# A change to a kernel

A Trainium2 kernel in Tile for eight cores. Each change is traced through the code before it is run; then its result is given, and at the end why.

## The inputs

From the reference program:

~~~python
D_MODEL = 1024
BATCH = 1
SEQ = 512
DEPTH = 1
DEC_BATCH = 1
DEC_SEQ = 1024
PAST_LEN = 128
HEAD_DIM = 64
ATTN_HEADS = 8
ATTN_WIDTH = ATTN_HEADS * HEAD_DIM
DILATION_PATTERNS = ((128, 1), (512, 4), (2048, 16))
ATTN_BLOCK = 64
ROPE_THETA = 10000.0
GLA_HEADS = 4
GLA_DK = 64
GLA_DV = 128
GLA_KW = GLA_HEADS * GLA_DK
GLA_VW = GLA_HEADS * GLA_DV
GLA_GATE_RANK = 16
GLA_TAU = 16.0
GLA_CHUNK = 64
MIX_WIDTH = ATTN_WIDTH + GLA_VW
D_FF = -(-8 * D_MODEL // (3 * 256)) * 256
EPS = 1e-6
MASK_VALUE = -1e30
SPLIT_SIZES = (ATTN_WIDTH, ATTN_WIDTH, ATTN_WIDTH, GLA_KW, GLA_KW, GLA_VW, GLA_VW, GLA_GATE_RANK, GLA_GATE_RANK)
IN_COLS = sum(SPLIT_SIZES)
kernel_name = "hybrid_dilated_attn_gla_encoder"
_drawn_inputs = setup_float32
def setup_float32(seed: int = 0) -> dict:
    key = jax.random.key(0)
    ks = jax.random.split(key, 16)
    f32 = jnp.float32
    nrm = lambda k, shape, scale: jax.random.normal(k, shape, f32) * scale
    return {
        "x_prompt": nrm(ks[0], (BATCH, SEQ, D_MODEL), 1.0),
        "x_sample": nrm(ks[1], (DEC_BATCH, DEC_SEQ, D_MODEL), 1.0),
        "norm1_g": 1.0 + nrm(ks[2], (DEPTH, D_MODEL), 0.02),
        "w_in": nrm(ks[3], (DEPTH, D_MODEL, IN_COLS), D_MODEL ** -0.5),
        "gate_up_fwd": nrm(ks[4], (DEPTH, GLA_GATE_RANK, GLA_KW), GLA_GATE_RANK ** -0.5),
        "gate_bias_fwd": nrm(ks[5], (DEPTH, GLA_KW), 0.1),
        "gate_up_bwd": nrm(ks[6], (DEPTH, GLA_GATE_RANK, GLA_KW), GLA_GATE_RANK ** -0.5),
        "gate_bias_bwd": nrm(ks[7], (DEPTH, GLA_KW), 0.1),
        "gla_norm_g": 1.0 + nrm(ks[8], (DEPTH, GLA_VW), 0.02),
        "w_out": nrm(ks[9], (DEPTH, MIX_WIDTH, D_MODEL), MIX_WIDTH ** -0.5),
        "norm2_g": 1.0 + nrm(ks[10], (DEPTH, D_MODEL), 0.02),
        "w_gate": nrm(ks[11], (DEPTH, D_MODEL, D_FF), D_MODEL ** -0.5),
        "w_up": nrm(ks[12], (DEPTH, D_MODEL, D_FF), D_MODEL ** -0.5),
        "w_down": nrm(ks[13], (DEPTH, D_FF, D_MODEL), D_FF ** -0.5),
        "final_norm_g": 1.0 + nrm(ks[14], (D_MODEL,), 0.02),
    }
def setup_float32(seed=0):
    import zlib
    import numpy as np
    out = dict(_drawn_inputs(seed))
    spreads = {}
    factors = {'norm1_g': 3.055,
     'gate_bias_fwd': 3.949,
     'gate_bias_bwd': 4.168,
     'gla_norm_g': 6.898,
     'norm2_g': 4.208,
     'final_norm_g': 2.873}
    for name, (base, spread) in spreads.items():
        noise = np.random.default_rng([zlib.crc32(name.encode()), seed]).standard_normal(out[name].shape)
        drawn = base * np.exp(spread * noise) if base else spread * noise
        out[name] = jnp.asarray(drawn.astype(out[name].dtype))
    for name, factor in factors.items():
        out[name] = (out[name] * factor).astype(out[name].dtype)
    return out
def setup_inputs():
    return {k: jnp.asarray(v).astype(jnp.bfloat16) for k, v in setup_float32(0).items()}
~~~

## The kernel

This version passes the check below. Parts that the changes do not touch are left out, as marked.

~~~python
import numpy as np
import concourse.bass as bass
from concourse import mybir
BF = mybir.dt.bfloat16
F32 = mybir.dt.float32
AF = mybir.ActivationFunctionType
OP = mybir.AluOpType
AX = mybir.AxisListType
EPS = 1e-6
NEG = -1e30
def input_shard_spec():
    return {}
def _tables():
    import ml_dtypes
    eye = np.eye(128, dtype=np.float32)
    s = np.arange(128)[:, None]
    c = np.arange(128)[None, :]
    rot = np.zeros((128, 128), np.float32)
    for base in (0, 64):
        for i in range(32):
            rot[base + i + 32, base + i] = -1.0
            rot[base + i, base + i + 32] = 1.0
    w = np.arange(256)[None, :] - 64
    b1 = np.where(np.abs(w - s) <= 64, 0.0, NEG)
    b4 = np.zeros((2, 128, 256))
    for h in range(2):
        j = 128 * h + np.arange(128)[:, None]
        jj = np.arange(256)[None, :]
        m = (np.abs(j - jj) <= 64).astype(int) + ((j - jj) % 4 == 0).astype(int)
        b4[h] = np.where(m == 0, NEG, np.log(np.maximum(m, 1)))
    b4 = b4.transpose(1, 0, 2).reshape(128, 512)
    const = np.concatenate([eye, rot, b1, b4], 1).astype(ml_dtypes.bfloat16)
    tri = []
    for d in range(2):
        causal = (s < c) if d else (s <= c)
        t64 = ((s // 64) == (c // 64)) & causal
        t32 = ((s // 32) == (c // 32)) & causal
        tri.append(np.concatenate([t64, t32[:, 0:64]], 1))
    tri = np.stack(tri).astype(ml_dtypes.bfloat16)
    inv = 10000.0 ** (-np.arange(0, 64, 2, dtype=np.float32) / 64)
    rope = []
    for r in range(8):
        pos = np.concatenate([64 * r + np.arange(64), 64 * (15 - r) + np.arange(64),
                              32 * r + np.arange(32), 32 * (15 - r) + np.arange(32)])
        ang = pos[None, :].astype(np.float32) * np.tile(inv, 4)[:, None]
        rope.append(np.concatenate([np.cos(ang), np.sin(ang)], 1))
    return const, tri, np.stack(rope).astype(ml_dtypes.bfloat16)
def kernel(tc, ins, outs):
    nc = tc.nc
    const_np, tri_np, rope_np = _tables()
    t_const = nc.inline_tensor(const_np, name="t_const")
    t_tri = nc.inline_tensor(tri_np, name="t_tri")
    t_rope = nc.inline_tensor(rope_np, name="t_rope")
    pid = nc.partition_id()
    dr = pid % 2
    xp, xs = ins["x_prompt"][0], ins["x_sample"][0]
    w_in = ins["w_in"][0].rearrange("(k p) c -> p k c", p=128)
    grp = [list(range(8))]
    from contextlib import ExitStack
    es = ExitStack()
    with es:
        wt = es.enter_context(tc.sbuf_pool(name="wt", bufs=1))
        ps = es.enter_context(tc.psum_pool(name="ps", bufs=2))
        bp = es.enter_context(tc.sbuf_pool(name="bp", bufs=1))
        def bank(tag):
            return ps.tile([128, 512], F32, tag=tag, name=tag)
        W0, G0, X0, D0 = 0, 18432, 63488, 113664
        def at_(shape, dt, off, name):
            return wt.tile(shape, dt, offset=off, name=name)
        sendQ = at_([64, 8, 576], BF, W0, "sendQ")
        sendGV = at_([128, 8, 576], BF, W0 + 9216, "sendGV")
        wout = at_([128, 8, 1024], BF, W0, "wout")
        wg = [at_([128, 2816], BF, G0 + 5632 * k, f"wg{k}") for k in range(8)]
        wi = {}
        off = X0
        for n, wd, c0 in (("q", 512, 0), ("k", 512, 512), ("v", 512, 1024), ("vg", 512, 2048), ("og", 512, 2560),
                          ("qg", 256, 1536), ("kg", 256, 1792)):
# ... lines 78 to 80 left out
        wr = at_([128, 8, 64], BF, off, "wr")
        wu = [at_([128, 2816], BF, X0 + 5632 * k, f"wu{k}") for k in range(8)]
        og = at_([128, 4, 192], F32, X0 + 45056, "og")
        osq = at_([128, 4, 192], BF, X0 + 48128, "osq")
        qT = at_([65, 1536], BF, D0, "qT")
        kT = at_([65, 1536], BF, D0 + 3072, "kT")
        vaT = at_([64, 1536], BF, D0 + 6144, "vaT")
        Vn = at_([128, 12, 128], BF, D0 + 9216, "Vn")
        Vc = at_([128, 12, 128], BF, D0 + 12288, "Vc")
        recvQ = at_([64, 8, 576], BF, D0 + 15360, "recvQ")
        st = at_([128, 32, 128], BF, D0 + 15360, "st")
        recvGV = at_([128, 8, 576], BF, D0 + 24576, "recvGV")
        la = at_([128, 4, 192], F32, D0 + 33792, "la")
        zm = at_([128, 4, 192], F32, D0 + 36864, "zm")
        cum = at_([128, 4, 192], F32, D0 + 39936, "cum")
        junk = at_([128, 1024], BF, D0 + 43008, "junk")
        junk2 = at_([64, 1024], BF, D0 + 6144, "junk2")
        kn = at_([128, 8, 128], BF, D0 + 33792, "kn")
        vgn = at_([128, 8, 128], BF, D0 + 35840, "vgn")
        knp = at_([64, 8, 128], BF, D0 + 37888, "knp")
        vgp = at_([64, 8, 128], BF, D0 + 39936, "vgp")
        wdn = [at_([128, 2, 1024], BF, D0 + 4096 * k, f"wdn{k}") for k in range(11)]
        csa = bp.tile([128, 256], BF, name="csa")
        csb = bp.tile([128, 768], BF, name="csb")
        ident, rot = csa[:, 0:128], csa[:, 128:256]
        b1, b4 = csb[:, 0:256], csb[:, 256:768]
        tri = bp.tile([128, 192], BF, name="tri")
        rope = bp.tile([128, 2, 192], BF, name="rope")
        gr = bp.tile([28, 128], BF, name="gr")
        gv = bp.tile([128, 28], F32, name="gv")
        g1, g2, gfin, gg = gv[:, 0:8], gv[:, 8:16], gv[:, 16:24], gv[:, 24:28]
        xo0 = bp.tile([128, 1024], BF, name="xo0")
        xo1 = bp.tile([64, 1024], BF, name="xo1")
        xnT = bp.tile([128, 8, 192], BF, name="xnT")
        smask = bp.tile([128, 4, 192], BF, name="smask")
        ones = bp.tile([128, 128], BF, name="ones")
        mhalf = bp.tile([128, 1], F32, name="mhalf")
        epst = bp.tile([128, 1], F32, name="epst")
        wr32 = bp.tile([128, 8, 32], BF, name="wr32")
        rT = bp.tile([65, 192], BF, name="rT")
        upz = bp.tile([65, 4, 128], BF, name="upz")
        sendD = bp.tile([128, 8, 4], F32, name="sendD")
        recvD = bp.tile([128, 8, 4], F32, name="recvD")
        stT = bp.tile([128, 8, 128], F32, name="stT")
        sog = bp.tile([128, 4, 192], BF, name="sog")
        recvA = bp.tile([64, 8, 192], BF, name="recvA")
        recvG = bp.tile([128, 8, 192], BF, name="recvG")
        sendA = at_([64, 8, 192], BF, D0 + 41984, "sendA")
        sendG = bp.tile([128, 8, 192], BF, name="sendG")
        rg = bp.tile([128, 4, 192], F32, name="rg")
        osg = bp.tile([128, 4, 192], BF, name="osg")
        mixG = bp.tile([128, 4, 192], BF, name="mixG")
        nc.scalar.preload_act_table_set("natural_log_exp_and_others")
        nc.sync.dma_start(xo0[0:64, :], xs[bass.ds(pid * 64, 64), :])
        nc.sync.dma_start(xo0[64:128, :], xs[bass.ds(960 - pid * 64, 64), :])
        nc.sync.dma_start(xo1[0:32, :], xp[bass.ds(pid * 32, 32), :])
        nc.sync.dma_start(xo1[32:64, :], xp[bass.ds(480 - pid * 32, 32), :])
        nc.sync.dma_start(csa[:], t_const[:, 0:256])
        nc.sync.dma_start(gr[0:8, :], ins["norm1_g"][0].rearrange("(k p) -> k p", p=128))
        def load_wi(n, i):
            t, c = wi[n, i]
            return nc.sync.dma_start(t[:], w_in[:, :, c:c + 256])
        def after(dma, behind):
            tc.add_manual_dep(dma.ins, behind.ins.name, mybir.DependencyInfo(mybir.DependencyClass.Sync, mybir.DependencyReason.DATA),
                              reason="load behind the exchange")
        nc.vector.memset(ones[:], 1.0)
        nc.vector.memset(mhalf[:], -0.5)
        nc.vector.memset(epst[:], EPS)
        nc.vector.memset(upz[:], 0.0)
        nc.vector.memset(wr[:], 0.0)
        nc.gpsimd.memset(rT[64:65, :], 1.0)
        nc.sync.dma_start(wr32[:], w_in[:, :, 3072:3104])
        load_wi("q", 0)
        for i, d in enumerate(("fwd", "bwd")):
            nc.sync.dma_start(upz[32 * i:32 * i + 16, :, 64 * i:64 * i + 64],
                              ins["gate_up_" + d][0].rearrange("r (h k) -> r h k", h=4))
            nc.sync.dma_start(upz[64:65, :, 64 * i:64 * i + 64], ins["gate_bias_" + d][0:1].rearrange("o (h k) -> o h k", h=4))
        load_wi("q", 1)
        nc.sync.dma_start(rope[:].rearrange("p a t -> p (a t)"), t_rope[bass.ds(pid, 1)].rearrange("o p c -> p (o c)"))
        for n, i in (("k", 0), ("k", 1), ("v", 0), ("v", 1), ("qg", 0), ("kg", 0), ("vg", 0), ("vg", 1)):
            load_wi(n, i)
        nc.sync.dma_start(csb[:], t_const[:, 256:1024])
        nc.sync.dma_start(tri[:], t_tri[bass.ds(dr, 1)].rearrange("o p c -> p (o c)"))
        for i, (n, k) in enumerate((("norm2_g", 8), ("final_norm_g", 8), ("gla_norm_g", 4))):
            v = ins[n] if n == "final_norm_g" else ins[n][0]
            nc.sync.dma_start(gr[8 * i + 8:8 * i + 8 + k, :], v.rearrange("(k p) -> k p", p=128))
        load_wi("og", 0)
        load_wi("og", 1)
        def load_wg(k):
            return nc.sync.dma_start(wg[k][:], ins["w_gate"][0][k * 128:(k + 1) * 128, :])
        def load_wu(k):
            return nc.sync.dma_start(wu[k][:], ins["w_up"][0][k * 128:(k + 1) * 128, :])
        nc.gpsimd.memset(smask[:], 1.0)
        nc.gpsimd.memset(smask[:, :, 0:128:64], 0.0)
        nc.gpsimd.memset(smask[:, :, 128:192:32], 0.0)
        nc.gpsimd.memset(kT[64:65, :], 1.0)
        nc.gpsimd.memset(Vn[:, :, 64:128], 1.0)
        nc.gpsimd.memset(Vc[:, :, 64:128], 1.0)
        nc.gpsimd.memset(sendGV[0:64, 1:8:2, 0:384], 0.0)
        nc.gpsimd.memset(sendGV[64:128, 0:8:2, 0:384], 0.0)
        nc.gpsimd.memset(sendD[:], 0.0)
        with tc.sbuf_pool(name="rot", bufs=2) as rp:
            rr = rp.tile([128, 4], F32, tag="rr", name="rr", bufs=1)
            nc.scalar.activation(junk[:], xo0[:], AF.Square, scale=1.0 / 32, accum_out=rr[:, 0:1])
            nc.vector.scalar_tensor_tensor(junk2[:], xo1[:], 1.0 / 1024, xo1[:], op0=OP.mult, op1=OP.mult, accum_out=rr[0:64, 1:2])
            dg0 = rp.tile([128, 128], BF, tag="dg0", name="dg0", bufs=1)
            dg1 = rp.tile([64, 64], BF, tag="dg1", name="dg1", bufs=1)
            for i, (dg, n) in enumerate(((dg0, 128), (dg1, 64))):
                rs = rr[0:n, 2 + i:3 + i]
                nc.vector.tensor_scalar(rs, rr[0:n, i:i + 1], EPS, None, op0=OP.add)
                nc.gpsimd.tensor_tensor(rs, rs, mhalf[0:n], op=OP.pow)
                nc.vector.tensor_scalar(dg[:], ident[0:n, 0:n], rs, None, op0=OP.mult)
            for i in range(8):
                pw = bank("o")
                for j in range(4):
                    nc.tensor.matmul(pw[:, j * 128:(j + 1) * 128], lhsT=ones[:], rhs=ones[:], start=j == 0, stop=j == 3, skip_group_check=True)
            pg_ = ps.tile([128, 1024], BF, tag="tr", name="pg_")
            nc.tensor.transpose(pg_[:, 0:8], gr[0:8, :], ident[0:8, 0:8])
            nc.vector.tensor_copy(gv[:, 0:8], pg_[:, 0:8])
            nc.vector.tensor_copy(wr[:, :, 0:16], wr32[:, :, 0:16])
            nc.vector.tensor_copy(wr[:, :, 32:48], wr32[:, :, 16:32])
            for kp in range(4):
                pt = bank("tr" if kp % 2 == 0 else "mm")
                for e in range(2):
                    k = kp * 2 + e
                    for xo, n, dg, c in ((xo0, 128, dg0, 0), (xo1, 64, dg1, 128)):
                        nc.tensor.matmul(pt[:, e * 192 + c:e * 192 + c + n], lhsT=xo[0:n, k * 128:(k + 1) * 128], rhs=dg[:],
                                         start=e == 0 and c == 0, stop=e == 1 and c > 0, skip_group_check=True)
                if kp % 2 == 0:
                    for e in range(2):
                        k = kp * 2 + e
                        nc.scalar.activation(xnT[:, k, :], pt[:, e * 192:(e + 1) * 192], AF.Copy, scale=g1[:, k:k + 1])
                else:
                    nc.vector.tensor_tensor(xnT[:, kp * 2:kp * 2 + 2, :], pt[:, 0:384].rearrange("p (e t) -> p e t", e=2),
                                            g1[:, kp * 2:kp * 2 + 2].unsqueeze(2).to_broadcast([128, 2, 192]), op=OP.mult)
            def proj(n, i, tag="mm"):
                p = bank(tag)
                for e in range(2):
                    for k in range(8):
                        nc.tensor.matmul(p[:, e * 192:(e + 1) * 192], lhsT=wi[n, i][0][:, k, e * 128:(e + 1) * 128],
                                         rhs=xnT[:, k, :], start=k == 0, stop=k == 7)
                return p[:, 0:384].rearrange("p (e t) -> p e t", e=2)
# ... lines 223 to 247 left out
            for col, n in ((0, "q"), (192, "k"), (384, "v")):
                for jp in range(2):
                    pv = proj(n, jp)
                    if n != "v":
                        qc = rp.tile([128, 384], BF, tag="qc", name="qc")
                        qs = rp.tile([128, 384], BF, tag="qs", name="qs")
# ... lines 254 to 266 left out
            with tc.collective(replica_groups=grp, shared_outs=[recvQ[:]], sems=1) as cc:
                iq = cc.remote_dma_broadcast_einops(recvQ[:], sendQ[:], remote_sem=cc.sems[0], rearrange="R p S f -> S p R f")
                cc.wait_inc(cc.sems[0], iq, acquire=[recvQ[:]])
            for k in range(2):
                after(load_wg(k), cc.last_trigger)
            REV = ((slice(127, None, -1), 0, 128), (slice(191, 127, -1), 128, 64))
# ... lines 273 to 287 left out
            with tc.collective(replica_groups=grp, shared_outs=[recvGV[:], recvD[:]], sems=2) as cc:
                i0 = cc.remote_dma_broadcast_einops(recvD[:], sendD[:], remote_sem=cc.sems[0], rearrange="R p S f -> S p R f")
                i1 = cc.remote_dma_broadcast_einops(recvGV[:], sendGV[:], remote_sem=cc.sems[1], rearrange="R p S f -> S p R f")
                cc.wait_inc(cc.sems[0], i0, acquire=[recvD[:]])
                cc.wait_inc(cc.sems[1], i1, acquire=[recvGV[:]])
            wo_src = ins["w_out"][0].rearrange("(k p) c -> p k c", p=128)
            for k in range(2, 8):
# ... lines 295 to 299 left out
            pg2 = ps.tile([128, 1024], BF, tag="tr", name="pg2")
            nc.tensor.transpose(pg2[:, 0:28], gr[:], ident[0:28, 0:28])
            nc.vector.tensor_copy(gv[:, 8:28], pg2[:, 8:28])
            for jp in range(2):
                pv = proj("og", jp)
                sge = rp.tile([128, 384], F32, tag="row", name="sge")
                sgm = rp.tile([128, 384], F32, tag="sgm", name="sgm", bufs=1)
# ... lines 307 to 321 left out
            for g in range(3):
                t0 = g * 512
                pv = ps.tile([128, 1024], BF, tag="tr", name="pv")
# ... lines 325 to 332 left out
            Q = lambda r, a, b: recvGV[:, r, a:b]
            for dst, dstp, col, eng in ((kn, knp, 192, 0), (vgn, vgp, 384, 1)):
                pk = ps.tile([128, 1024], BF, tag="tr", name="pk")
# ... lines 336 to 341 left out
                pk = ps.tile([128, 1024], BF, tag="tr", name="pk")
# ... lines 343 to 348 left out
            atp = rp.tile([64, 8, 64], BF, tag="atp", name="atp", bufs=1)
            at = rp.tile([128, 8, 128], BF, tag="at", name="at", bufs=1)
# ... lines 351 to 364 left out
            pkvs = {}
            def state_step(seq, n):
                kk, vv, wd, dc, so = (knp, vgp, 32, 2, 0) if seq == 0 else (kn, vgn, 64, 0, 16)
                if n % 4 == 0:
# ... lines 369 to 390 left out
            for n in range(15):
                state_step(0, n)
                state_step(1, n)
            po = bank("mm")
            for r in range(8):
                nc.tensor.matmul(po[:, r * 64:(r + 1) * 64], lhsT=vgp[:, r, :], rhs=atp[:, r, :],
                                 start=r == 0, stop=False, skip_group_check=True)
            for n in range(1, 16):
                r, par = (n, 0) if n < 8 else (15 - n, 1)
                nc.tensor.matmul(po[:, r * 64 + 32 * par:r * 64 + 32 * par + 32], lhsT=st[:, n, :],
                                 rhs=Q(r, 128 + 32 * par, 160 + 32 * par), start=False, stop=n == 15, skip_group_check=True)
            nc.scalar.activation(sendG[:, :, 128:192], po[:].rearrange("p (r t) -> p r t", r=8), AF.Copy)
            poa, pob = bank("mm"), bank("mm")
            for r in range(8):
                po = poa if r < 4 else pob
                nc.tensor.matmul(po[:, (r % 4) * 128:(r % 4 + 1) * 128], lhsT=vgn[:, r, :], rhs=at[:, r, :],
                                 start=r % 4 == 0, stop=False, skip_group_check=True)
            for n in range(1, 16):
                r, par = (n, 0) if n < 8 else (15 - n, 1)
                po = poa if r < 4 else pob
                c = (r % 4) * 128 + 64 * par
                nc.tensor.matmul(po[:, c:c + 64], lhsT=st[:, 16 + n, :], rhs=Q(r, 64 * par, 64 * par + 64),
                                 start=False, stop=n in (11, 15), skip_group_check=True)
            for hf, po in ((1, pob), (0, poa)):
                nc.scalar.activation(sendG[:, 4 * hf:4 * hf + 4, 0:128], po[:].rearrange("p (r t) -> p r t", r=4), AF.Copy)
            attention(nc, bank, rp, 512, 1024, qT, kT, Vn, Vc, ident, b1, b4, sendA)
            pw = bank("mm")
            for j in range(12):
                nc.tensor.matmul(pw[:, 0:384], lhsT=ones[:], rhs=sendG[:, 0:2, :], start=True, stop=True)
            with tc.collective(replica_groups=grp, shared_outs=[recvG[:], recvA[:]], sems=2) as cc:
                ig = cc.remote_dma_broadcast_einops(recvG[:], sendG[:], remote_sem=cc.sems[0], rearrange="R p S f -> S p R f")
                ia = cc.remote_dma_broadcast_einops(recvA[:], sendA[:], remote_sem=cc.sems[1], rearrange="R p S f -> S p R f")
                cc.wait_inc(cc.sems[0], ig, acquire=[recvG[:]])
                cc.wait_inc(cc.sems[1], ia, acquire=[recvA[:]])
            for k in range(4, 8):
                after(load_wu(k), cc.last_trigger)
            wd_src = ins["w_down"][0].rearrange("(k p) c -> p k c", p=128)
            for k in range(11):
                after(nc.sync.dma_start(wdn[k][:], wd_src[:, 2 * k:2 * k + 2, :]), cc.last_trigger)
            for jp in range(2):
                js = slice(jp * 2, jp * 2 + 2)
                nc.vector.tensor_tensor(og[:, js, 0:128], recvG[:, 4 * jp:4 * jp + 4:2, 0:128], recvG[:, 4 * jp + 1:4 * jp + 4:2, 127::-1], op=OP.add)
                nc.vector.tensor_tensor(og[:, js, 128:192], recvG[:, 4 * jp:4 * jp + 4:2, 128:192], recvG[:, 4 * jp + 1:4 * jp + 4:2, 191:127:-1],
                                        op=OP.add)
                nc.scalar.activation(osq[:, js, :], og[:, js, :], AF.Square)
                p = bank("tr")
                nc.tensor.matmul(p[:, 0:384], lhsT=ones[:], rhs=osq[:, js, :], start=True, stop=True)
                rgv = rg[:, js, :]
                nc.scalar.activation(rgv, p[:, 0:384].rearrange("p (e t) -> p e t", e=2), AF.Ln, bias=epst[:], scale=1.0 / 128)
                nc.scalar.activation(rgv, rgv, AF.Exp, scale=-0.5)
                nc.gpsimd.tensor_tensor(osg[:, js, :], og[:, js, :], sog[:, js, :], op=OP.mult)
                nc.vector.tensor_tensor(mixG[:, js, :], osg[:, js, :], rg[:, js, :], op=OP.mult)
        with tc.sbuf_pool(name="sb", bufs=1) as sb, tc.sbuf_pool(name="sr", bufs=3) as sr:
            mixA = sb.tile([128, 4, 192], BF, name="mixA")
            nc.vector.tensor_copy(mixA[0:64], recvA[:, 0:8:2, :])
            nc.vector.tensor_copy(mixA[64:128], recvA[:, 1:8:2, :])
            hT = sb.tile([128, 8, 192], F32, name="hT")
            hsq = at_([128, 8, 192], BF, X0 + 45056, "hsq")
            hg = sb.tile([128, 8, 192], BF, name="hg")
            hn = sb.tile([128, 8, 192], BF, name="hn")
            pss = bank("o")
            for mp in range(4):
                p = bank("mm" if mp % 2 == 0 else "s")
                for e in range(2):
                    m = mp * 2 + e
                    c = e * 192
                    nc.tensor.matmul(p[:, c:c + 128], lhsT=xo0[:, m * 128:(m + 1) * 128], rhs=ident, start=e == 0, stop=False,
                                     skip_group_check=True)
                    nc.tensor.matmul(p[:, c + 128:c + 192], lhsT=xo1[:, m * 128:(m + 1) * 128], rhs=ident[0:64, 0:64], start=False,
                                     stop=False, skip_group_check=True)
                    for k in (4, 5, 6, 7, 0, 1, 2, 3):
                        rhs = mixA[:, k, :] if k < 4 else mixG[:, k - 4, :]
                        nc.tensor.matmul(p[:, c:c + 192], lhsT=wout[:, k, m * 128:(m + 1) * 128], rhs=rhs,
                                         start=False, stop=k == 3, skip_group_check=True)
                pv = p[:, 0:384].rearrange("p (e t) -> p e t", e=2)
                nc.scalar.activation(hsq[:, mp * 2:mp * 2 + 2, :], pv, AF.Square)
                nc.vector.tensor_tensor(hg[:, mp * 2:mp * 2 + 2, :], pv, g2[:, mp * 2:mp * 2 + 2].unsqueeze(2).to_broadcast([128, 2, 192]),
                                        op=OP.mult)
                nc.vector.tensor_copy(hT[:, mp * 2:mp * 2 + 2, :], pv)
                for e in range(2):
                    m = mp * 2 + e
                    nc.tensor.matmul(pss[:, 0:192], lhsT=ones[:], rhs=hsq[:, m, :], start=m == 0, stop=m == 7)
            for i in range(3):
                pw = bank("tr")
                for j in range(4):
                    nc.tensor.matmul(pw[:, j * 128:(j + 1) * 128], lhsT=ones[:], rhs=hsq[:, 7, 0:128], start=j == 0, stop=j == 3, skip_group_check=True)
            r2 = sb.tile([128, 192], F32, name="r2")
            nc.scalar.activation(r2[:], pss[:, 0:192], AF.Ln, bias=epst[:], scale=1.0 / 1024)
            nc.scalar.activation(r2[:], r2[:], AF.Exp, scale=-0.5)
            dums = sb.tile([1, 1], F32, name="dums")
            nc.scalar.activation(dums[:], r2[0:1, 0:1], AF.Silu)
            for k in range(0, 8, 2):
                nc.vector.tensor_tensor(hn[:, k:k + 2, :], hg[:, k:k + 2, :], r2[:].unsqueeze(1).to_broadcast([128, 2, 192]), op=OP.mult)
            act = at_([128, 22, 192], BF, W0, "act")
            for m in range(22):
                p = bank("mm" if m % 2 == 0 else "s")
                for e, w in ((0, wg), (1, wu)):
                    for k in range(8):
                        nc.tensor.matmul(p[:, e * 192:(e + 1) * 192], lhsT=w[k][:, m * 128:(m + 1) * 128], rhs=hn[:, k, :],
                                         start=k == 0, stop=k == 7)
                sg = sr.tile([128, 192], F32, tag="sg", name="sg")
                nc.scalar.activation(sg[:], p[:, 0:192], AF.Silu)
                nc.vector.tensor_tensor(act[:, m, :], sg[:], p[:, 192:384], op=OP.mult)
            yT = at_([128, 8, 192], F32, X0 + 12288, "yT")
            ysq = at_([128, 8, 192], BF, X0 + 18432, "ysq")
            yg = at_([128, 8, 192], BF, X0 + 21504, "yg")
            pst = bank("o")
            pst2 = bank("o")
            yn0 = at_([128, 1024], F32, X0, "yn0")
            yn1 = at_([64, 1024], F32, X0 + 4096, "yn1")
            for m in range(8):
                p = bank("mm" if m % 2 == 0 else "s")
                for k in range(22):
                    nc.tensor.matmul(p[:, 0:192], lhsT=wdn[k // 2][:, k % 2, m * 128:(m + 1) * 128], rhs=act[:, k, :], start=k == 0, stop=k == 21)
                nc.vector.tensor_tensor(yT[:, m, :], p[:, 0:192], hT[:, m, :], op=OP.add)
                nc.scalar.activation(ysq[:, m, :], yT[:, m, :], AF.Square)
                nc.vector.tensor_scalar(yg[:, m, :], yT[:, m, :], gfin[:, m:m + 1], None, op0=OP.mult)
                nc.tensor.matmul(pst[:, 0:1], lhsT=ysq[:, m, 0:128], rhs=ones[:, 0:1], start=m == 0, stop=m == 7)
                nc.tensor.matmul(pst2[0:64, 0:1], lhsT=ysq[:, m, 128:192], rhs=ones[:, 0:1], start=m == 0, stop=m == 7)
                pt = ps.tile([128, 1024], BF, tag="tr", name="pt")
                nc.tensor.transpose(pt[:, 0:128], yg[:, m, 0:128], ident)
                nc.tensor.transpose(pt[0:64, 128:256], yg[:, m, 128:192], ident)
                nc.scalar.activation(yn0[:, m * 128:(m + 1) * 128], pt[:, 0:128], AF.Copy)
                nc.scalar.activation(yn1[:, m * 128:(m + 1) * 128], pt[0:64, 128:256], AF.Copy)
            rf = sb.tile([128, 2], F32, name="rf")
            for c, pp, n in ((0, pst, 128), (1, pst2, 64)):
                nc.vector.tensor_scalar(rf[0:n, c:c + 1], pp[0:n, 0:1], 1.0 / 1024, EPS, op0=OP.mult, op1=OP.add)
                nc.gpsimd.tensor_tensor(rf[0:n, c:c + 1], rf[0:n, c:c + 1], mhalf[0:n], op=OP.pow)
            f0 = at_([128, 1024], BF, X0 + 8192, "f0")
            f1 = at_([64, 1024], BF, X0 + 10240, "f1")
            nc.vector.tensor_scalar(f0[:], yn0[:], rf[:, 0:1], None, op0=OP.mult)
            nc.vector.tensor_scalar(f1[:], yn1[:], rf[0:64, 1:2], None, op0=OP.mult)
            a0 = at_([128, 8, 1024], BF, G0, "a0")
            a1 = at_([64, 8, 1024], BF, G0 + 16384, "a1")
            with tc.collective(replica_groups=grp, shared_outs=[a0[:], a1[:]], sems=2) as cc:
                i0 = cc.remote_dma_broadcast_einops(a0[:], f0[:], remote_sem=cc.sems[0], repeat="R p f -> S p R f")
                i1 = cc.remote_dma_broadcast_einops(a1[:], f1[:], remote_sem=cc.sems[1], repeat="R p f -> S p R f")
                cc.wait_inc(cc.sems[0], i0, acquire=[a0[:]])
                cc.wait_inc(cc.sems[1], i1, acquire=[a1[:]])
            op_, os_ = outs[0][0], outs[1][0]
            nc.sync.dma_start(os_[0:512].rearrange("(r p) f -> p r f", p=64), a0[0:64])
            nc.sync.dma_start(os_[512:1024].rearrange("(r p) f -> p r f", p=64), a0[64:128, ::-1, :])
            nc.sync.dma_start(op_[0:256].rearrange("(r p) f -> p r f", p=32), a1[0:32])
            nc.sync.dma_start(op_[256:512].rearrange("(r p) f -> p r f", p=32), a1[32:64, ::-1, :])
def attention(nc, bank, rp, off, S, qT, kT, Vn, Vc, ident, b1, b4, sendA):
    T = S // 128
    H = S // 512
    t0 = off // 128
    def window(i):
        lo, hi = max(0, 128 * i - 64), min(S, 128 * i + 192)
        return lo, hi, lo - (128 * i - 64)
    def scores(rows, st, mv):
        for pair in range(T // 2):
            p = bank("s")
            nc.tensor.matmul(p[:], lhsT=ident, rhs=b1.unsqueeze(1).to_broadcast([128, 2, 256]), start=True, stop=False,
                             skip_group_check=True)
            cells = []
            for e in range(2):
                i = pair * 2 + e
                lo, hi, c0 = window(i)
                nc.tensor.matmul(p[:, 256 * e + c0:256 * e + c0 + hi - lo], lhsT=st[0:rows, off + 128 * i:off + 128 * (i + 1)],
                                 rhs=mv[0:rows, off + lo:off + hi], start=False, stop=e == 1, skip_group_check=True)
                cells.append((i, 256 * e + c0, lo, hi))
            yield 0, pair, p, cells
        if H == 1:
            p = bank("s")
            nc.tensor.matmul(p[:], lhsT=ident, rhs=b4[:, 0:128].unsqueeze(1).to_broadcast([128, 4, 128]), start=True, stop=False,
                             skip_group_check=True)
            for r in range(4):
                nc.tensor.matmul(p[:, 128 * r:128 * (r + 1)], lhsT=st[0:rows, off + r:off + S:4], rhs=mv[0:rows, off + r:off + S:4],
                                 start=False, stop=r == 3, skip_group_check=True)
            yield 1, 0, p, None
        else:
            for r in range(4):
                p = bank("s")
                nc.tensor.matmul(p[:], lhsT=ident, rhs=b4, start=True, stop=False, skip_group_check=True)
                for h in range(2):
                    nc.tensor.matmul(p[:, 256 * h:256 * (h + 1)], lhsT=st[0:rows, off + 512 * h + r:off + 512 * (h + 1):4],
                                     rhs=mv[0:rows, off + r:off + S:4], start=False, stop=h == 1, skip_group_check=True)
                yield 2, r, p, None
    nm = rp.tile([128, 16], BF, tag="nm", name="nm")
    for kind, idx, p, cells in scores(64, qT, kT):
        if kind == 0:
            i0 = idx * 2
            if i0 == 0 or i0 + 2 == T:
                for i, c, lo, hi in cells:
                    nc.vector.tensor_reduce(nm[:, i:i + 1], p[:, c:c + hi - lo], AX.X, OP.max, negate=True)
            else:
                nc.vector.tensor_reduce(nm[:, i0:i0 + 2], p[:].rearrange("p (e w) -> p e w", e=2), AX.X, OP.max, negate=True)
        elif kind == 1:
            nc.vector.tensor_reduce(nm[:, T:T + 4], p[:].rearrange("p (e w) -> p e w", e=4), AX.X, OP.max, negate=True)
        else:
            nc.vector.tensor_reduce(nm[:, T + 2 * idx:T + 2 * idx + 2], p[:].rearrange("p (e w) -> p e w", e=2), AX.X, OP.max,
                                    negate=True)
    for c in range(H):
        pa, pb = bank("s"), bank("s")
        for e in range(4):
            nc.tensor.matmul(pa[64:65, 128 * e:128 * (e + 1)], lhsT=nm[:, 4 * c + e:4 * c + e + 1], rhs=ident,
                             start=e == 0, stop=e == 3, skip_group_check=True)
        for r in range(4):
            col = T + (r if H == 1 else 2 * r + c)
            nc.tensor.matmul(pb[64:65, r:512:4], lhsT=nm[:, col:col + 1], rhs=ident, start=r == 0, stop=r == 3, skip_group_check=True)
        row = rp.tile([65, 512], F32, tag="row", name="row")
        nc.scalar.activation(row[64:65, :], pa[64:65, :], mybir.ActivationFunctionType.Copy)
        nc.vector.tensor_tensor(qT[64:65, off + 512 * c:off + 512 * (c + 1)], row[64:65, :], pb[64:65, :], op=OP.min)
    O = [bank("o") for _ in range(H)]
    begun = [False] * H
    def pv(c, out_sl, lhsT, rhs):
        nc.tensor.matmul(O[c][:, out_sl], lhsT=lhsT, rhs=rhs, start=not begun[c], stop=False, skip_group_check=True)
        begun[c] = True
    for kind, idx, p, cells in scores(65, kT, qT):
        PT = rp.tile([128, 512], BF, tag="PT", name="PT", bufs=3)
# ... lines 603 to 616 left out
    for c in range(H):
        rs_ = rp.tile([65, 512], F32, tag="row", name="rsum")
        rs = rs_[0:64, :]
        nc.scalar.activation(rs, O[c][64:128, :], mybir.ActivationFunctionType.Ln)
        nc.scalar.activation(rs, rs, mybir.ActivationFunctionType.Exp, scale=-1.0)
# ... lines 622 to 632 left out
~~~

## The check

Each version is built for the chip and then run in the instruction-level simulator with its race detector on. The run must end, and the outputs must be finite and agree with the reference within bounds. A version can fail by a data race, a semaphore race, a deadlock, NaN or inf, wrong values, a read of memory that it has not written, or a refusal by the build. The simulator fills memory that was never written with NaN and refuses most reads of bytes that still belong to an earlier tile. Tile gives a tile its slot at its first write; tiles of one tag take their slots in the order in which the code first writes them, while other ready work may be reordered; a deadlock over slots is found when the kernel is built. The race detector takes semaphore waits and drains, with what follows from them, as order. Queue order serves between TensorE's matmuls and transposes, except in the row-tile case below; on another engine it does not order a compute instruction's write after an earlier compute instruction's read, whatever the distance. It also counts as data races, when nothing orders them, two engines on one PSUM bank and 32-partition quadrant, reads included; two matmuls from different row tiles of one tiling mode into one bank and quadrant; and two Pool instructions in which different Q7 cores both read or both write the same 16 partitions, the cores being counted from each operand's start partition. A wait on an engine's compute instruction covers its earlier compute instructions. Most reads of SBUF or PSUM bytes last written under another tensor's name are refused, padding included.

## Change 1, to the kernel above

~~~diff
--- before.py
+++ after.py
@@ -1,6 +1,8 @@
 import numpy as np
 import concourse.bass as bass
 from concourse import mybir
+from concourse.libnrt import (TRN2_NUM_CORES_PER_NODE, PhysicalAddress, get_dma_mask_from_physical,
+                              logical_to_physical_core_id)
 BF = mybir.dt.bfloat16
 F32 = mybir.dt.float32
 AF = mybir.ActivationFunctionType
@@ -10,6 +12,15 @@
 NEG = -1e30
 def input_shard_spec():
     return {}
+def _route(arm):
+    rank = arm.logical % 8
+    dst = logical_to_physical_core_id(arm.logical - rank, arm.node_id_4, trn_type="TRN2")
+    assert dst // 8 == arm.pa.phys // 8
+    return rank, PhysicalAddress.from_phys(dst), get_dma_mask_from_physical(arm.pa.phys, dst)
+def _arrivals(arm):
+    base = arm.logical - arm.logical % 8
+    phys = [logical_to_physical_core_id(base + r, arm.node_id_4, trn_type="TRN2") for r in range(8)]
+    return sum(bin(get_dma_mask_from_physical(p, phys[0])).count("1") for p in phys)
 def _tables():
     import ml_dtypes
     eye = np.eye(128, dtype=np.float32)
@@ -29,7 +40,8 @@
         m = (np.abs(j - jj) <= 64).astype(int) + ((j - jj) % 4 == 0).astype(int)
         b4[h] = np.where(m == 0, NEG, np.log(np.maximum(m, 1)))
     b4 = b4.transpose(1, 0, 2).reshape(128, 512)
-    const = np.concatenate([eye, rot, b1, b4], 1).astype(ml_dtypes.bfloat16)
+    fold = eye + np.roll(eye, 64, axis=0)
+    const = np.concatenate([eye, rot, b1, b4, fold], 1).astype(ml_dtypes.bfloat16)
     tri = []
     for d in range(2):
         causal = (s < c) if d else (s <= c)
@@ -101,9 +113,9 @@
         vgp = at_([64, 8, 128], BF, D0 + 39936, "vgp")
         wdn = [at_([128, 2, 1024], BF, D0 + 4096 * k, f"wdn{k}") for k in range(11)]
         csa = bp.tile([128, 256], BF, name="csa")
-        csb = bp.tile([128, 768], BF, name="csb")
+        csb = bp.tile([128, 896], BF, name="csb")
         ident, rot = csa[:, 0:128], csa[:, 128:256]
-        b1, b4 = csb[:, 0:256], csb[:, 256:768]
+        b1, b4, fold = csb[:, 0:256], csb[:, 256:768], csb[:, 768:896]
         tri = bp.tile([128, 192], BF, name="tri")
         rope = bp.tile([128, 2, 192], BF, name="rope")
         gr = bp.tile([28, 128], BF, name="gr")
@@ -159,7 +171,7 @@
         nc.sync.dma_start(rope[:].rearrange("p a t -> p (a t)"), t_rope[bass.ds(pid, 1)].rearrange("o p c -> p (o c)"))
         for n, i in (("k", 0), ("k", 1), ("v", 0), ("v", 1), ("qg", 0), ("kg", 0), ("vg", 0), ("vg", 1)):
             load_wi(n, i)
-        nc.sync.dma_start(csb[:], t_const[:, 256:1024])
+        nc.sync.dma_start(csb[:], t_const[:, 256:1152])
         nc.sync.dma_start(tri[:], t_tri[bass.ds(dr, 1)].rearrange("o p c -> p (o c)"))
         for i, (n, k) in enumerate((("norm2_g", 8), ("final_norm_g", 8), ("gla_norm_g", 4))):
             v = ins[n] if n == "final_norm_g" else ins[n][0]
@@ -444,7 +456,7 @@
             mixA = sb.tile([128, 4, 192], BF, name="mixA")
             nc.vector.tensor_copy(mixA[0:64], recvA[:, 0:8:2, :])
             nc.vector.tensor_copy(mixA[64:128], recvA[:, 1:8:2, :])
-            hT = sb.tile([128, 8, 192], F32, name="hT")
+            hT = sb.tile([128, 8, 192], BF, name="hT")
             hsq = at_([128, 8, 192], BF, X0 + 45056, "hsq")
             hg = sb.tile([128, 8, 192], BF, name="hg")
             hn = sb.tile([128, 8, 192], BF, name="hn")
@@ -491,47 +503,69 @@
                 sg = sr.tile([128, 192], F32, tag="sg", name="sg")
                 nc.scalar.activation(sg[:], p[:, 0:192], AF.Silu)
                 nc.vector.tensor_tensor(act[:, m, :], sg[:], p[:, 192:384], op=OP.mult)
-            yT = at_([128, 8, 192], F32, X0 + 12288, "yT")
-            ysq = at_([128, 8, 192], BF, X0 + 18432, "ysq")
-            yg = at_([128, 8, 192], BF, X0 + 21504, "yg")
-            pst = bank("o")
-            pst2 = bank("o")
-            yn0 = at_([128, 1024], F32, X0, "yn0")
-            yn1 = at_([64, 1024], F32, X0 + 4096, "yn1")
+            gfb = sb.tile([128, 1024], BF, name="gfb")
+            gfp = sb.tile([128, 512], BF, name="gfp")
+            gf_src = ins["final_norm_g"].rearrange("(o c) -> o c", o=1)
+            nc.sync.dma_start(gfb[:], gf_src.to_broadcast([128, 1024]))
+            for n in range(2):
+                nc.sync.dma_start(gfp[64 * n:64 * n + 64, :], gf_src[:, 512 * n:512 * n + 512].to_broadcast([64, 512]))
+            f0 = at_([128, 1024], BF, X0, "f0")
+            f1 = at_([128, 512], BF, X0 + 2048, "f1")
+            tmp = at_([128, 512], F32, X0 + 3072, "tmp")
+            jk = at_([128, 512], BF, X0 + 5120, "jk")
+            a0 = at_([128, 8, 1024], BF, G0, "a0")
+            a1 = at_([128, 8, 512], BF, G0 + 16384, "a1")
+            ss = sb.tile([128, 8], F32, name="ss")
+            foldf = sb.tile([128, 128], F32, name="foldf")
+            nc.gpsimd.tensor_copy(foldf[:], fold)
+            def rinv(dst, src):
+                nc.vector.tensor_scalar(dst, src, 1.0 / 1024, EPS, op0=OP.mult, op1=OP.add)
+                nc.gpsimd.tensor_tensor(dst, dst, mhalf[:], op=OP.pow)
+            pS = [bank("o"), bank("o")]
             for m in range(8):
-                p = bank("mm" if m % 2 == 0 else "s")
-                for k in range(22):
-                    nc.tensor.matmul(p[:, 0:192], lhsT=wdn[k // 2][:, k % 2, m * 128:(m + 1) * 128], rhs=act[:, k, :], start=k == 0, stop=k == 21)
-                nc.vector.tensor_tensor(yT[:, m, :], p[:, 0:192], hT[:, m, :], op=OP.add)
-                nc.scalar.activation(ysq[:, m, :], yT[:, m, :], AF.Square)
-                nc.vector.tensor_scalar(yg[:, m, :], yT[:, m, :], gfin[:, m:m + 1], None, op0=OP.mult)
-                nc.tensor.matmul(pst[:, 0:1], lhsT=ysq[:, m, 0:128], rhs=ones[:, 0:1], start=m == 0, stop=m == 7)
-                nc.tensor.matmul(pst2[0:64, 0:1], lhsT=ysq[:, m, 128:192], rhs=ones[:, 0:1], start=m == 0, stop=m == 7)
-                pt = ps.tile([128, 1024], BF, tag="tr", name="pt")
-                nc.tensor.transpose(pt[:, 0:128], yg[:, m, 0:128], ident)
-                nc.tensor.transpose(pt[0:64, 128:256], yg[:, m, 128:192], ident)
-                nc.scalar.activation(yn0[:, m * 128:(m + 1) * 128], pt[:, 0:128], AF.Copy)
-                nc.scalar.activation(yn1[:, m * 128:(m + 1) * 128], pt[0:64, 128:256], AF.Copy)
-            rf = sb.tile([128, 2], F32, name="rf")
-            for c, pp, n in ((0, pst, 128), (1, pst2, 64)):
-                nc.vector.tensor_scalar(rf[0:n, c:c + 1], pp[0:n, 0:1], 1.0 / 1024, EPS, op0=OP.mult, op1=OP.add)
-                nc.gpsimd.tensor_tensor(rf[0:n, c:c + 1], rf[0:n, c:c + 1], mhalf[0:n], op=OP.pow)
-            f0 = at_([128, 1024], BF, X0 + 8192, "f0")
-            f1 = at_([64, 1024], BF, X0 + 10240, "f1")
-            nc.vector.tensor_scalar(f0[:], yn0[:], rf[:, 0:1], None, op0=OP.mult)
-            nc.vector.tensor_scalar(f1[:], yn1[:], rf[0:64, 1:2], None, op0=OP.mult)
-            a0 = at_([128, 8, 1024], BF, G0, "a0")
-            a1 = at_([64, 8, 1024], BF, G0 + 16384, "a1")
+                nc.tensor.matmul(pS[m // 4][:, (m % 4) * 128:(m % 4 + 1) * 128], lhsT=hT[:, m, 0:128], rhs=ident, start=m % 4 == 0, stop=False,
+                                 skip_group_check=True)
+            for k in range(22):
+                for n in range(2):
+                    nc.tensor.matmul(pS[n][:], lhsT=act[:, k, 0:128], rhs=wdn[k // 2][:, k % 2, n * 512:(n + 1) * 512], start=False,
+                                     stop=k == 21, skip_group_check=True)
+            pP = bank("tr")
+            for m in range(4):
+                for n in range(2):
+                    nc.tensor.matmul(pP[64 * n:64 * n + 64, m * 128:(m + 1) * 128], lhsT=hT[:, 4 * n + m, 128:192], rhs=ident, start=m == 0, stop=False,
+                                     skip_group_check=True)
+            for k in range(22):
+                for n in range(2):
+                    nc.tensor.matmul(pP[64 * n:64 * n + 64, :], lhsT=act[:, k, 128:192], rhs=wdn[k // 2][:, k % 2, n * 512:(n + 1) * 512], start=False,
+                                     stop=k == 21, skip_group_check=True)
             with tc.collective(replica_groups=grp, shared_outs=[a0[:], a1[:]], sems=2) as cc:
-                i0 = cc.remote_dma_broadcast_einops(a0[:], f0[:], remote_sem=cc.sems[0], repeat="R p f -> S p R f")
-                i1 = cc.remote_dma_broadcast_einops(a1[:], f1[:], remote_sem=cc.sems[1], repeat="R p f -> S p R f")
-                cc.wait_inc(cc.sems[0], i0, acquire=[a0[:]])
-                cc.wait_inc(cc.sems[1], i1, acquire=[a1[:]])
+                def gather(i, dst, src):
+                    for arm in tc.SwitchCoreId([mybir.EngineType.Pool], n=2 * TRN2_NUM_CORES_PER_NODE):
+                        rank, pa, mask = _route(arm)
+                        cc.remote_dma(dst[:, rank, :], src[:], remote_sem=cc.sems[i], pid=pa.pnc, routing_id=pa.rid, dma_engine_mask=mask)
+                        if rank == 0:
+                            cc.wait_inc(cc.sems[i], _arrivals(arm), acquire=[dst[:]])
+                for n in range(2):
+                    nc.scalar.activation(jk[:], pS[n][:], AF.Square, accum_out=ss[:, n:n + 1])
+                nc.vector.tensor_tensor(ss[:, 2:3], ss[:, 0:1], ss[:, 1:2], op=OP.add)
+                rinv(ss[:, 2:3], ss[:, 2:3])
+                nc.scalar.activation(tmp[:], pS[1][:], AF.Copy, scale=ss[:, 2:3])
+                nc.vector.scalar_tensor_tensor(f0[:, 0:512], pS[0][:], ss[:, 2:3], gfb[:, 0:512], op0=OP.mult, op1=OP.mult)
+                nc.vector.tensor_tensor(f0[:, 512:1024], tmp[:], gfb[:, 512:1024], op=OP.mult)
+                gather(0, a0, f0)
+                nc.scalar.activation(jk[:], pP[:], AF.Square, accum_out=ss[:, 3:4])
+                pf = bank("mm")
+                nc.tensor.matmul(pf[:, 0:1], lhsT=foldf[:], rhs=ss[:, 3:4], start=True, stop=True)
+                rinv(ss[:, 4:5], pf[:, 0:1])
+                nc.vector.scalar_tensor_tensor(f1[:], pP[:], ss[:, 4:5], gfp[:], op0=OP.mult, op1=OP.mult)
+                gather(1, a1, f1)
             op_, os_ = outs[0][0], outs[1][0]
             nc.sync.dma_start(os_[0:512].rearrange("(r p) f -> p r f", p=64), a0[0:64])
             nc.sync.dma_start(os_[512:1024].rearrange("(r p) f -> p r f", p=64), a0[64:128, ::-1, :])
-            nc.sync.dma_start(op_[0:256].rearrange("(r p) f -> p r f", p=32), a1[0:32])
-            nc.sync.dma_start(op_[256:512].rearrange("(r p) f -> p r f", p=32), a1[32:64, ::-1, :])
+            for n in range(2):
+                ns = slice(512 * n, 512 * n + 512)
+                nc.sync.dma_start(op_[0:256, ns].rearrange("(r p) f -> p r f", p=32), a1[64 * n:64 * n + 32])
+                nc.sync.dma_start(op_[256:512, ns].rearrange("(r p) f -> p r f", p=32), a1[64 * n + 32:64 * n + 64, ::-1, :])
 def attention(nc, bank, rp, off, S, qT, kT, Vn, Vc, ident, b1, b4, sendA):
     T = S // 128
     H = S // 512
~~~

### Trace

1. The hunks, in order.
 - Imports of `concourse.libnrt` helpers; new `_route` and `_arrivals`.
 - `const` gains `fold`; `csb` grows from 768 to 896 columns, and its load reads `t_const[:, 256:1152]`.
 - `hT` goes from F32 to BF.
 - The down projection becomes token-major. `pS` takes two "o" banks, `pP` one "tr" bank and `pf` one "mm" bank. New SBUF names are `gfb`, `gfp`, `ss`, `foldf`, `tmp`, `jk`, with new shapes for `f1` and `a1`.
 - The final broadcast becomes `cc.remote_dma` inside `tc.SwitchCoreId`, with the norm computed inside the collective.
 - The prompt output goes out as four DMAs, by column half.

2. Constants. The width is 128+128+256+512+128 = 1152, so columns 256:1152 are 896, which matches `csb`. Within it `b4` is 256:768 and `fold` is 768:896. `np.roll(eye, 64, axis=0)` puts a one at row (j+64)%128 of column j, so `fold.T @ s` adds partitions j and j+64. The indices agree.

3. Space, in bytes per partition. `wt` ends at 113664+45056 = 158720. `bp` comes to about 36032 with the added 256. `sb` is now 1536+3072+3072+3072+768+32+2048+1024+32+512 = 15168, and `sr` is 2304. The total is 212224 against about 212,800, leaving about 600. The sum for "rot" has lines left out and cannot be formed, and growth there is only 256. No refusal follows from the printed lines.

4. Does `pS` accumulate properly? For m=0, `start` clears the bits of bank pS[0] on all four quadrants and writes columns 0:128. For m=1..3 the columns have clear bits, so they are overwritten. m=4 starts pS[1], and m=7 fills its columns 384:512. Then k=0..21 adds `act[:, k, 0:128]` times 512 columns of `wdn[k // 2]`, into both banks. K is 128 and M is 128. The identity product turns `hT` feature-major into token-major. The values are h + down, as before, with h rounded to bf16.

5. Do the two halves of `pP` clear each other? n=0 writes partitions 0:64 and n=1 writes 64:128. The Trainium skill's PSUM page limits a clear to the bank times the written quadrants, so m=0 with n=1 clears quadrants 2 and 3 only. All 128 rows are used, so these are column tiles and no different row tiles meet. At m=3 and k=21 the same split holds. Closed by the quadrant boundary at 64.

6. PSUM slots. "o" was last used by `pss`, whose reader is the `Ln` before `hn`. The two new "o" tiles take the two buffers once earlier ones release. "tr" was last used by the three warm-up `pw` tiles. `pf` takes an "mm" buffer after the gate loop. No tile waits for a later one of its own tag.

7. Operands of the norm. `scalar_tensor_tensor` has one PSUM tensor, one SBUF tensor and a `[128, 1]` scalar. `rinv` uses VectorE for the PSUM read of `pf`, and Pool sees only `ss`, `mhalf`, `csb` and `foldf`, all in SBUF. The `foldf` matmul is F32 on both sides. Columns 0, 1, 2, 3 and 4 of `ss` are written before their reads; 5 to 7 are never read. `gfb` and `gfp` are filled whole by DMA: rows 0:64 of `gfp` hold columns 0:512 of the gain and rows 64:128 hold 512:1024. This agrees with `pP`.

8. Layout of `a1`: rows 64n to 64n+32 hold the first 32 prompt positions of a rank, and the next 32 the mirrored block. The output DMAs use 64*n:64*n+32 and then the reversed ranks. Correct for a core that has received all eight slots.

9. Who writes `a0`? `dst = logical_to_physical_core_id(arm.logical - rank, ...)`. For logical 0, rank is 0 and dst is logical 0. For logical 3, rank is 3 and dst is logical 0. For logical 7, dst is again logical 0. The one `cc.remote_dma(dst[:, rank, :], src[:], ...)` per arm therefore lands in the first core's `a0`, slots 0 to 7, and nowhere else. The old `repeat="R p f -> S p R f"` broadcast delivered to every core.

10. Does the wait match? Only `if rank == 0` executes `cc.wait_inc(cc.sems[i], _arrivals(arm), acquire=[dst[:]])`, and its count sums the mask bits of all eight senders to that core. One increment per engine would meet it exactly. Peers wait on nothing from rank 0 at this point, so rank 0's Pool stalling in gather(0) before its later `pow` creates no cycle.

11. What do ranks 1 to 7 read then? After the collective every core runs `nc.sync.dma_start(os_[0:512].rearrange(...), a0[0:64])` and the other five output DMAs, with no condition on `pid`. On core 3, `a0` lies at G0, bytes 18432 to 34816. The last writes there are the loads of `wg0`, `wg1` and part of `wg2` (5632 bytes each), since no remote write arrives. `a1`, at 34816 to 43008, covers the rest of `wg2`, then `wg3` and part of `wg4`. Is there a local write under the names `a0` or `a1`? None is printed: each core's own slot also goes to rank 0. Could the acquire count as a write? It lies in the rank 0 arm, which core 3 does not take.

12. So on seven cores the output DMAs read bytes last written under the names of the gate weights, which the check refuses. On rank 0 the reads are covered. It matters only if the other cores are run with the same checks; they must at least run, because their `f0` and `f1` feed rank 0. What `shared_outs` marks on a core that receives nothing is not printed.

13. Remaining places. `f0`, `f1`, `tmp` and `jk` end at X0+6144, inside `wu0` and `wu1`, whose last readers are the gate matmuls; data dependence through `act` places the new writes behind those. `jk` is written only by ScalarE, and never read.

14. Weighing. The arithmetic, PSUM groups, slots and semaphore count hold. The one fault found is the read of `a0` and `a1` on ranks 1 to 7, certain on every schedule if those cores are checked. The forecast is a refused read of another tile's bytes. A pass remains possible if only the first core's reads and outputs count.

Verdict before the run: it reads memory that it has not written, or goes out of bounds (chance of passing: 38 in 100).

### Result

The version read memory that it had not written, or went out of bounds.

~~~text
concourse.bass_interp.WorkerFailure: Worker process crashed during simulation: 2 (exit code 1), 5 (exit code 1), 7 (exit code 1)
Worker 2 raised RuntimeError: Attempt to read data for sbuf tensor a0_1795 (id: 167) accessed memory that's potentially conflicting with
- wg0_113 (line 81, id: 9)
- wg1_114 (line 81, id: 10)
- wg2_115 (line 81, 
~~~

## Trying a fix

Steps 9, 11 and 12 found it. Worker 2 is a core whose `a0` receives nothing; its first conflicts, `wg0`, `wg1` and `wg2`, are step 11's list, cut there. Every core stores its outputs, so every core needs all eight slots; `gather` must push to every core.

~~~diff
--- before.py
+++ after.py
@@ -541,9 +541,6 @@
             with tc.collective(replica_groups=grp, shared_outs=[a0[:], a1[:]], sems=2) as cc:
                 def gather(i, dst, src):
-                    for arm in tc.SwitchCoreId([mybir.EngineType.Pool], n=2 * TRN2_NUM_CORES_PER_NODE):
-                        rank, pa, mask = _route(arm)
-                        cc.remote_dma(dst[:, rank, :], src[:], remote_sem=cc.sems[i], pid=pa.pnc, routing_id=pa.rid, dma_engine_mask=mask)
-                        if rank == 0:
-                            cc.wait_inc(cc.sems[i], _arrivals(arm), acquire=[dst[:]])
+                    inc = cc.remote_dma_broadcast_einops(dst[:], src[:], remote_sem=cc.sems[i], repeat="R p f -> S p R f")
+                    cc.wait_inc(cc.sems[i], inc, acquire=[dst[:]])
                 for n in range(2):
                     nc.scalar.activation(jk[:], pS[n][:], AF.Square, accum_out=ss[:, n:n + 1])
~~~

Each core now receives eight slots of `a0` and `a1`, and its stores wait for the returned counts. Shapes fit: `f0` is [128, 1024] and `f1` is [128, 512], against the same with eight ranks between. The token-major projection and the norm inside the collective stay. New risks are the second push behind Pool's `pow`, a semaphore race between the pushes, and a fault or wrong value in the new arithmetic that the refused read hid. These look small. Chance of passing: 85 in 100.

The patched version passed the check.

The run confirms that a push to every core ends the refused read; the patched version was not run on a chip. It cures the fault for the check but gives up the gather to one core, and `_route` and `_arrivals` stay unused. "`gather` must push to every core" is too strong: storing only on the rank 0 core, untried, would also remove these reads. "Every core needs all eight slots" holds only while every core stores and has no local write under the names `a0` and `a1`.

## Why change 1 failed

The deciding rule, that a read of bytes last written under another name is refused, comes from the checker. `cc.wait_inc` supplies no bytes; it makes later uses of the acquired buffer wait for a count. Before the change, `repeat="R p f -> S p R f"` gave `a0` and `a1` a writer on every core. By the code, the missing writes leave rank 0's result unaffected.

On a chip. Only the checker objects to this; by the code and the pages no harm to the result on a chip follows (not run).

The trace in hindsight. The forecast was right, and steps 9 and 11 decided it. Recounted, `a0` ends at 34816 and `a1` at 43008, as stated; the space total of 212224 also holds.

Step 10 is false in "rank 0's Pool stalling in gather(0)": here, on `cc.sems[i]`, `cc.wait_inc` without `block_collective=True` executes nothing and holds no engine. The conclusion of no cycle survives. "One increment per engine" there was a guess, and the patched version no longer rests on it.

Step 12's doubt, "only if the other cores are run with the same checks", is settled: workers 2, 5 and 7 crashed. Its doubt about `shared_outs` is settled too, since the declaration did not count as a write.

To carry over. When a broadcast to all cores becomes sends to one core, check every later read of the receive buffer on the cores that no longer receive, especially where the buffer overlays earlier tiles.
